# A change to a kernel

A Trainium2 kernel in Tile. Each change is traced through the code before it is run; then its result is given, and at the end why.

## The inputs

From the reference program:

~~~python
D_MODEL = 1024
BATCH = 1
SEQ = 256
DEPTH = 1
D_MIX = D_MODEL
ATT_HEADS = 8
ATT_KV_HEADS = 2
ATT_HEAD_DIM = D_MIX // 16
ATT_WIDTH = ATT_HEADS * ATT_HEAD_DIM
ATT_KV_WIDTH = ATT_KV_HEADS * ATT_HEAD_DIM
WINDOW = 128
MLSTM_HEADS = 4
MLSTM_WIDTH = D_MIX - ATT_WIDTH
MLSTM_HEAD_DIM = MLSTM_WIDTH // MLSTM_HEADS
MLSTM_CHUNK = 64
QK_CONV_WIDTH = 4
IN_COLS = ATT_WIDTH + 2 * ATT_KV_WIDTH + 4 * MLSTM_WIDTH + 2 * MLSTM_HEADS
X_HEADS = 4
X_HEAD_DIM = D_MODEL // X_HEADS
MEM_LEN = 256
D_FF = 2816
FFN_CONV_WIDTH = 3
RMS_EPS = 1e-6
NEG_BIG = -1e30
DEPTH_2 = 2
CHUNK = 64
N_A = max(1, DEPTH_2 // 2)
N_B = DEPTH_2 - N_A
GDN_HEADS = 8
GDN_HEAD_DIM = 128
GDN_WIDTH = GDN_HEADS * GDN_HEAD_DIM
CONV_WIDTH = 4
SB_HEADS = 16
SB_HEAD_DIM = 64
SB_WIDTH = SB_HEADS * SB_HEAD_DIM
Q_BLOCK = 128
EPS = 1e-6
_drawn_inputs = setup_inputs
def setup_inputs(seed=0):
    out = dict(first_inputs(seed))
    for name, value in second_inputs(seed + 1).items():
        if name != "x":
            out[name + "_2"] = value
    return out
def setup_inputs(seed=0):
    import zlib
    import numpy as np
    out = dict(_drawn_inputs(seed))
    spreads = {}
    factors = {'norm_mix_g': 6.434,
     'conv_qk_b': 8.0,
     'attn_sinks': 4.001,
     'norm_xattn_g': 8.0,
     'norm_mem_g': 8.0,
     'norm_ffn_g': 3.789,
     'conv_ffn_b': 5.439,
     'norm_final_g': 2.83,
     'norm_g_2': 8.0,
     'b_ada_2': 2.899,
     'a_log_a_2': 3.215,
     'o_gain_a_2': 8.0,
     'kv_norm_g_2': 8.0,
     'b_ada_kv_2': 8.0,
     'k_gain_2': 8.0,
     'q_gain_b_2': 8.0}
    for name, (base, spread) in spreads.items():
        noise = np.random.default_rng([zlib.crc32(name.encode()), seed]).standard_normal(out[name].shape)
        drawn = base * np.exp(spread * noise) if base else spread * noise
        out[name] = jnp.asarray(drawn.astype(out[name].dtype))
    for name, factor in factors.items():
        out[name] = (out[name] * factor).astype(out[name].dtype)
    return out
~~~

## The kernel

This version passes the check below. Parts that the changes do not touch are left out, as marked.

~~~python
import math
from contextlib import ExitStack
import numpy as np
import concourse.bass as bass
import concourse.tile as tile
from concourse import mybir
from concourse._compat import with_exitstack
F32 = mybir.dt.float32
F32R = mybir.dt.float32r
BF16 = mybir.dt.bfloat16
AF = mybir.ActivationFunctionType
ALU = mybir.AluOpType
AX = mybir.AxisListType
PSUM = bass.MemoryType.PSUM
P = 128
T = 256
D = 1024
KT = 8
# ... lines 19 to 28 left out
def _layout(inp):
# ... lines 30 to 37 left out
    a["wg_m"] = np.ascontiguousarray(w_in[:, 2816:2824].reshape(KT, P, 8).transpose(1, 0, 2))
    w_out = i["w_out"][0]
    a["w_out"] = _chunks(np.concatenate([w_out[:512][perm], w_out[512:]], axis=0))
    a["wq"] = _chunks(i["wq_x"][0])
    a["wkv"] = _chunks(i["wkv_x"][0])
    a["wo"] = _chunks(i["wo_x"][0])
    up = i["w_up"][0]
    up = np.stack([up[:, :DFF].reshape(D, 22, P), up[:, DFF:].reshape(D, 22, P)], axis=2)
    a["w_up"] = _chunks(np.ascontiguousarray(up.reshape(D, 2 * DFF)))
    a["w_down"] = np.ascontiguousarray(
# ... lines 48 to 54 stand in the diff
    a["w_in_a"] = _chunks(np.ascontiguousarray(w_a[:, :4096]))
    a["wg_a"] = np.ascontiguousarray(w_a[:, 4096:].reshape(KT, P, 16).transpose(1, 0, 2))
    a["w_out_a"] = _chunks(i["w_out_a_2"][0])
    a["w_kv"] = _chunks(i["w_kv_2"])
    a["w_in_b"] = _chunks(i["w_in_b_2"][0])
    a["w_out_b"] = _chunks(i["w_out_b_2"][0])
    vec = []
    pos = 0
    def put(name, arr):
        nonlocal pos
        vec.append(np.asarray(arr, np.float32))
# ... lines 66 to 91 left out
    put("a_log", np.tile(i["a_log_a_2"][0][None], (P, 1)))
# ... lines 93 to 100 left out
    tab = []
    pos2 = 0
    def tput(name, arr):
        nonlocal pos2
        tab.append(np.asarray(arr, np.float32).reshape(P, -1))
        n = tab[-1].shape[1]
        _VEC[name] = (pos2, pos2 + n)
        pos2 += n
    tput("ident", np.eye(P))
    tput("ones", np.ones((P, P)))
    tput("bones", (r // 64 == c // 64))
    own = np.where(r >= c, r - c, 1e32)
    prev = np.where(c > r, r + P - c, 1e32)
    tput("dist", np.concatenate([own, prev, own], axis=1))
    tput("le", np.concatenate([(r <= c), np.ones((P, P))], axis=1))
    tput("gt", (r > c))
    tput("nge", -1.0 * (r >= c))
    tput("nones", -np.ones((P, P)))
# ... lines 119 to 126 stand in the diff
    tput("ohc", ohc)
    tput("mgt", np.where(r > c, NEG, 0.0))
    tput("mge", np.where(r >= c, NEG, 0.0))
    a["tab"] = np.ascontiguousarray(np.concatenate(tab, axis=1))
    return a
@with_exitstack
def body(ctx: ExitStack, tc: tile.TileContext, a, out, dbg=None):
    nc = tc.nc
    cp = ctx.enter_context(tc.tile_pool(name="cp", bufs=1))
    wp = ctx.enter_context(tc.tile_pool(name="wp", bufs=3))
    bp = ctx.enter_context(tc.tile_pool(name="bp", bufs=11))
    sp = ctx.enter_context(tc.tile_pool(name="sp", bufs=3))
    pm = ctx.enter_context(tc.tile_pool(name="pm", bufs=3, space=PSUM))
    pq = ctx.enter_context(tc.tile_pool(name="pq", bufs=5, space=PSUM))
    uid = [0]
    def nm(s):
        uid[0] += 1
        return f"{s}{uid[0]}"
    def big(dt=F32, shape=(P, KT, T)):
        return bp.tile(list(shape), dt, tag="big", name=nm("big"))
    def psm():
# ... lines 148 to 160 stand in the diff
    vec = cp.tile(list(a["vec"].shape), F32, name="vec")
    tab = cp.tile(list(a["tab"].shape), F32, name="tab")
    xT = big()
    memT = big()
# ... lines 165 to 171 stand in the diff
    def vr(name):
        s, e = _VEC[name]
        return vec[:, s:e]
    def tb(name, j=0, n=P):
        s = _VEC[name][0]
        return tab[:, s + j * n:s + (j + 1) * n]
    ident = tb("ident")
    ones = tb("ones")
    onec = ones[:, 0:1]
    mk16 = cp.tile([P, 3, P], BF16, name="mk16")
# ... lines 182 to 190 stand in the diff
        for s in (slice(0, h), slice(h, kt)):
            m = s.stop - s.start
            hi = wp.tile([P, m, n], F32R, tag="whi", name=nm("whi"), bufs=4)
            lo = wp.tile([P, m, n], F32R, tag="wlo", name=nm("wlo"), bufs=4)
            S.activation(hi, raw[:, s, :], AF.Copy)
            V.tensor_tensor(lo, raw[:, s, :], hi.bitcast(F32), op=ALU.subtract)
            out += [(hi[:, k, :], lo[:, k, :]) for k in range(m)]
        return out
    def split(src, hi, lo):
        S.activation(hi, src, AF.Copy)
        V.tensor_tensor(lo, src, hi.bitcast(F32), op=ALU.subtract)
    def proj(src, hh, n=2):
        wt = weights(src, KT, n * P)
        ps = psm()
        for k in range(KT):
            whi, wlo = wt[k]
            for m in range(n):
                ms = slice(m * P, (m + 1) * P)
                mm(ps[:, m, :], lhsT=whi[:, ms], rhs=hh[0][:, k, :],
                   start=(k == 0 and m == 0), stop=False, skip_group_check=True)
                mm(ps[:, m, :], lhsT=whi[:, ms], rhs=hh[1][:, k, :],
                   start=False, stop=False, skip_group_check=True)
                mm(ps[:, m, :], lhsT=wlo[:, ms], rhs=hh[0][:, k, :],
                   start=False, stop=(k == KT - 1), skip_group_check=True)
        return ps
    def proj_tok(src, hh):
        wt = weights(src, KT, T)
        ps = psm()
        for k in range(KT):
            whi, wlo = wt[k]
            for t in range(2):
                q = slice(t * P, (t + 1) * P)
                mm(ps[:, t, :], lhsT=hh[0][:, k, q], rhs=whi,
                   start=(k == 0 and t == 0), stop=False, skip_group_check=True)
                mm(ps[:, t, :], lhsT=hh[0][:, k, q], rhs=wlo,
                   start=False, stop=False, skip_group_check=True)
                mm(ps[:, t, :], lhsT=hh[1][:, k, q], rhs=whi,
                   start=False, stop=(k == KT - 1), skip_group_check=True)
        return ps
    def rstd(ss, n, shape=(P, T), tag=None, bufs=1):
        w = int(np.prod(shape[1:]))
        own = None if w in GEN else "rstd%d" % w
# ... lines 233 to 250 stand in the diff
        for k in range(KT):
            t = sm((P, T))
            V.tensor_scalar(t, x[:, k, :], vc(g, k), None, op0=ALU.mult)
            split(t, hi[:, k, :], lo[:, k, :])
        return hi, lo
    def bc2(ap):
# ... lines 257 to 291 stand in the diff
        ps = proj(a["wkv"][c], hm)
        V.tensor_tensor(kxT[:, 2 * c:2 * c + 2, :], ps, bc2(rm), op=ALU.mult)
    ssx = sumsq(xT)
    rx = rstd(ssx, D, tag="rs", bufs=2)
    hx = (big(F32R), big(F32R))
    for k in range(KT):
        t = sm((P, T))
        V.scalar_tensor_tensor(t, xT[:, k, :], vc("g_mix", k), rx, op0=ALU.mult, op1=ALU.mult)
        split(t, hx[0][:, k, :], hx[1][:, k, :])
    m1 = big()
    aqT, akT = m1[:, 0:4, :], m1[:, 4, :]
    av = m1[:, 5, :].rearrange("p (t n) -> p t n", t=2)
    mqk = big()
    m2 = big()
    mv = m2[:, 0:4, :].rearrange("p (t c) n -> p t (c n)", t=2)
    sg = m2[:, 4:8, :]
    for c in range(2):
        ps = proj(a["w_in"][c], hx)
        S.activation(aqT[:, 2 * c:2 * c + 2, :], ps, AF.Copy)
    wt = weights(a["w_in"][2], KT, T)
    ps = psm()
    pv = psq((P, 2, P))
    for k in range(KT):
        whi, wlo = wt[k]
        for i, (w, h) in enumerate(((whi, 0), (whi, 1), (wlo, 0))):
            mm(ps[:, 0, :], lhsT=w[:, 0:P], rhs=hx[h][:, k, :],
               start=(k == 0 and i == 0), stop=(k == KT - 1 and i == 2))
        for t in range(2):
            for i, (w, h) in enumerate(((whi, 0), (wlo, 0), (whi, 1))):
                mm(pv[:, t, :], lhsT=hx[h][:, k, t * P:(t + 1) * P], rhs=w[:, P:2 * P],
                   start=(k == 0 and i == 0 and t == 0), stop=(k == KT - 1 and i == 2),
                   skip_group_check=True)
    S.activation(akT, ps[:, 0, :], AF.Copy)
    S.activation(av, pv, AF.Copy)
    gw = cp.tile([P, KT, 8], F32, name="gw")
    nc.scalar.dma_start(out=gw, in_=a["wg_m"])
# ... lines 328 to 335 stand in the diff
            S.activation(y, ps, AF.Identity, scale=vc(names + str(taps - 1), j), bias=vc(bias, j))
        for s in range(1, taps):
            V.scalar_tensor_tensor(y[:, s:], ps[:, :T - s], vc(names + str(taps - 1 - s), j),
                                   y[:, s:], op0=ALU.mult, op1=ALU.add)
        return y
    for c in range(4):
# ... lines 342 to 354 stand in the diff
            for i, (w, h) in enumerate(((gwh, 0), (gwh, 1), (gwl, 0))):
                mm(pif[:, g, :], lhsT=w[:, k, g * 4:g * 4 + 4], rhs=hx[h][:, k, :],
                   start=(k == 0 and i == 0), stop=(k == KT - 1 and i == 2))
    rows_ = big()
    gi, gf, ge, gB, gG, gm = (rows_[0:4, i, :] for i in range(6))
    gA, gn, rd = gi, gf, ge
    one4 = ones[0:4, 0:1].to_broadcast([4, T])
# ... lines 362 to 375 stand in the diff
        PE.transpose(pac[:, t, :], gA[:, t * P:(t + 1) * P], ident[0:4, 0:4])
    acol = sm((P, 2, 4), "acol")
    V.tensor_copy(acol, pac)
    cat = (big(F32R), big(F32R))
    mx = sm((P, 8, 2), "mx")
    nmx = sm((P, 8, 2), "nmx")
    es = sm((P, 8, 2), "es")
    den = sm((P, 8, 2), "den")
    tscs = [big(F32, (P, 4, 384)) for _ in range(2)]
    tsc = [tscs[h // 4][:, h % 4, :] for h in range(8)]
    for h in range(8):
        j, b = h % 4, (h // 4) * 64
        bs = slice(b, b + 64)
        pss = psq((P, 384))
        mm(pss[:, 0:P], lhsT=aqT[bs, j, 0:P], rhs=akT[bs, 0:P], start=True, stop=True)
        mm(pss[:, P:384], lhsT=aqT[bs, j, P:T], rhs=akT[bs, :], start=True, stop=True)
        V.scalar_tensor_tensor(tsc[h], tb("dist", 0, 384), -8.0 * 2.0 ** -(h + 1), pss,
                               op0=ALU.mult, op1=ALU.add)
        V.tensor_reduce(mx[:, h, 0:1], tsc[h][:, 0:P], axis=AX.X, op=ALU.max)
        V.tensor_reduce(mx[:, h, 1:2], tsc[h][:, P:384], axis=AX.X, op=ALU.max)
    sk = vr("sinks").unsqueeze(2).to_broadcast([P, 8, 2])
# ... lines 397 to 406 stand in the diff
    pos = {}
    for h in [0, 4, 1, 5, 2, 6, 3, 7]:
        j, b = h % 4, (h // 4) * 64
        bs = slice(b, b + 64)
        for n, q in ((0, slice(0, P)), (1, slice(P, 384))):
            V.tensor_scalar(tsc[h][:, q], tsc[h][:, q], den[:, h, n:n + 1], None, op0=ALU.mult)
        pt = psq((P, 384))
        for q in range(3):
            PE.transpose(pt[:, q * P:(q + 1) * P], tsc[h][:, q * P:(q + 1) * P], ident)
        pT = sm((P, 384))
        S.activation(pT, pt, AF.Copy)
        if b == 0:
            pos[j] = psq((P, T))
        po = pos[j]
        mm(po[bs, :], lhsT=av[:, 0, bs], rhs=pT[:, 0:T], start=True, stop=False)
        mm(po[bs, P:T], lhsT=av[:, 1, bs], rhs=pT[:, T:384], start=False, stop=True)
        if b:
            split(po, cat[0][:, j, :], cat[1][:, j, :])
    def onehot(h):
        o = sm((16, P), "oh", bufs=3)
        G.tensor_copy(o, ident[0:16, h:h + 1].to_broadcast([16, P]))
        return o
    pd = psq((4, T))
    for h in range(4):
        pe = psq((P, 384))
        oh = onehot(h)[0:4]
        mm(pe[:, 0:T], lhsT=oh, rhs=gn, start=True, stop=False, skip_group_check=True)
        mm(pe[:, T:384], lhsT=oh, rhs=gn[:, P:T], start=False, stop=False, skip_group_check=True)
# ... lines 435 to 442 stand in the diff
        s2 = sm((P, 384))
        V.scalar_tensor_tensor(s2, pss, 128.0 ** -0.5, W, op0=ALU.mult, op1=ALU.mult)
        pn = psq((P, T))
        hs = slice(h * P, (h + 1) * P)
        mm(pn, lhsT=mv[:, 0, hs], rhs=s2[:, 0:T], start=True, stop=False)
        mm(pn[:, P:T], lhsT=mv[:, 1, hs], rhs=s2[:, T:384], start=False, stop=True)
        oc = tb("ohc", h, 4)
        mm(pd, lhsT=oc, rhs=s2[:, 0:T], start=(h == 0), stop=False)
        mm(pd[:, P:T], lhsT=oc, rhs=s2[:, T:384], start=False, stop=(h == 3))
        V.tensor_tensor(sg[:, h, :], pn, sg[:, h, :], op=ALU.mult)
    S.activation(rd, pd, AF.Abs)
    V.tensor_tensor(rd, rd, gm, op=ALU.max)
    V.reciprocal(rd, rd)
    for h in range(4):
        pb = psq((P, T))
        mm(pb, lhsT=onehot(h)[0:4], rhs=rd, start=True, stop=True)
        t2 = sm((P, T))
        V.tensor_tensor(t2, sg[:, h, :], pb, op=ALU.mult)
        split(t2, cat[0][:, 4 + h, :], cat[1][:, 4 + h, :])
    for c in range(4):
        ps = proj_tok(a["wkv"][4 + c], hm)
        for t in range(2):
            V.tensor_scalar(vx[:, t, c * T:(c + 1) * T], ps[:, t, :], rmc[:, t:t + 1], None, op0=ALU.mult)
    def residual(src, hh, x):
        xn = big()
        for c in range(4):
            ps = proj(src[c], hh)
            V.tensor_tensor(xn[:, 2 * c:2 * c + 2, :], ps, x[:, 2 * c:2 * c + 2, :], op=ALU.add)
# ... lines 471 to 476 stand in the diff
    for c in range(4):
        ps = proj(a["wq"][c], hq)
        V.tensor_tensor(qxT[:, 2 * c:2 * c + 2, :], ps, bc2(rq), op=ALU.mult)
    cat2 = (big(F32R), big(F32R))
    for h in range(4):
        PT = sm((P, 2, T))
        for n in range(2):
            q = slice(n * P, (n + 1) * P)
            pss = psq((P, T))
            for d in range(2):
                mm(pss, lhsT=qxT[:, 2 * h + d, q], rhs=kxT[:, 2 * h + d, :], start=(d == 0), stop=(d == 1))
            m1 = sm((P, 3), "xm", bufs=3)
# ... lines 489 to 495 stand in the diff
            for m in range(2):
                PE.transpose(pt[:, m, :], p[:, m * P:(m + 1) * P], ident)
            S.activation(PT[:, :, q], pt, AF.Copy)
        for d in range(2):
            po = psq((P, T))
            cs = slice(h * 256 + d * P, h * 256 + (d + 1) * P)
            for m in range(2):
                mm(po, lhsT=vx[:, m, cs], rhs=PT[:, m, :], start=(m == 0), stop=(m == 1))
# ... lines 504 to 509 stand in the diff
    ul = [big(F32R) for _ in range(3)]
    for m in range(22):
        ps = proj(a["w_up"][m], hf)
# ... lines 513 to 519 stand in the diff
    x3 = big()
    for m in range(8):
        ps = psm()
        n = 0
        for hf_ in range(2):
            wt = weights(a["w_down"][2 * m + hf_], 11, P)
            for k in range(11):
                whi, wlo = wt[k]
                kk = hf_ * 11 + k
                for w, u in ((whi, uh), (whi, ul), (wlo, uh)):
                    mm(ps[:, 0, :], lhsT=w, rhs=u[kk // 8][:, kk % 8, :], start=(n == 0), stop=(n == 65))
# ... lines 531 to 541 stand in the diff
        V.scalar_tensor_tensor(y0[:, k, :], x3[:, k, :], vc("g_fin", k), r3, op0=ALU.mult, op1=ALU.mult)
    dump("x1", y0)
    def modulated(x, r, mg, sh):
        hi, lo = big(F32R), big(F32R)
        for k in range(KT):
            t = sm((P, T))
            V.scalar_tensor_tensor(t, x[:, k, :], mg[:, k:k + 1], r, op0=ALU.mult, op1=ALU.mult)
            V.tensor_scalar(t, t, sh[:, k:k + 1], None, op0=ALU.add)
            split(t, hi[:, k, :], lo[:, k, :])
        return hi, lo
    ry = rstd(sumsq(y0), D, tag="rs", bufs=2)
    ha = modulated(y0, ry, mg0, sh0)
    gwa = cp.tile([P, KT, 16], F32, name="gwa")
    nc.scalar.dma_start(out=gwa, in_=a["wg_a"])
    gwah = cp.tile([P, KT, 16], F32R, name="gwah")
    gwal = cp.tile([P, KT, 16], F32R, name="gwal")
    split(gwa, gwah, gwal)
    pg = psq((P, 2, 16))
    for t in range(2):
        for k in range(KT):
            for i, (w, h) in enumerate(((gwah, 0), (gwal, 0), (gwah, 1))):
                mm(pg[:, t, :], lhsT=ha[h][:, k, t * P:(t + 1) * P], rhs=w[:, k, :],
                   start=(k == 0 and i == 0), stop=(k == KT - 1 and i == 2))
# ... lines 565 to 602 stand in the diff
    V.tensor_tensor(rows[:, :, 8:16], rn[:, :, 8:16], beta, op=ALU.mult)
    prow = psq((16, 2, P))
    for t in range(2):
        PE.transpose(prow[:, t, :], rows[:, t, :], ident)
    rowT = sm((16, T), "rowT")
    V.tensor_copy(rowT, prow)
    AT_ = [big(F32, (P, 4, 384)) for _ in range(2)]
# ... lines 610 to 633 stand in the diff
        pe = psq((P, 384))
        mm(pe[:, 0:T], lhsT=gt, rhs=g0[:, 0:T], start=True, stop=False, skip_group_check=True)
        mm(pe[:, P:T], lhsT=ones, rhs=g0[:, T:384], start=False, stop=False, skip_group_check=True)
        mm(pe[:, T:384], lhsT=gt, rhs=g0[:, T:384], start=False, stop=False, skip_group_check=True)
# ... lines 638 to 699 stand in the diff
        Y1 = Ys[(2 * h + 1) // GB][:, (2 * h + 1) % GB, :]
        pv = psq((P, 3, P))
        vn = sm((P, 3, P))
        mm(pv[:, 0, :], lhsT=Y0, rhs=bV[:, 0, h, :], start=True, stop=True)
        S.activation(vn[:, 0, :], pv[:, 0, :], AF.Copy)
        mm(pv[:, 1, :], lhsT=U[h][:, P:T], rhs=vn[:, 0, :], start=True, stop=True)
        V.tensor_tensor(vn[:, 1, :], bV[:, 1, h, :], pv[:, 1, :], op=ALU.subtract)
        mm(pv[:, 2, :], lhsT=Y1, rhs=vn[:, 1, :], start=True, stop=True)
        S.activation(vn[:, 2, :], pv[:, 2, :], AF.Copy)
        po = psq((P, T))
        mm(po, lhsT=vn[:, 0, :], rhs=AT[h][:, 0:T], start=True, stop=False)
        mm(po[:, P:T], lhsT=vn[:, 2, :], rhs=AT[h][:, T:384], start=False, stop=True)
        sq = sm((P, T))
        S.activation(sq, po, AF.Square)
        pr = psq((P, T))
        mm(pr, lhsT=ones, rhs=sq, start=True, stop=True)
        r = rstd(pr, 128.0)
        t1 = sm((P, T))
        V.scalar_tensor_tensor(t1, po, vc("o_gain"), r, op0=ALU.mult, op1=ALU.mult)
        V.tensor_tensor(t1, t1, zs[:, h, :], op=ALU.mult)
        split(t1, cat3[0][:, h, :], cat3[1][:, h, :])
    y1 = big()
    for c in range(4):
        ps = proj(a["w_out_a"][c], cat3)
        for m in range(2):
            k = 2 * c + m
# ... lines 726 to 747 stand in the diff
        for c in range(4):
            ps = proj(src[c], hh)
            sq = sm((P, 2, T))
            S.activation(sq, ps, AF.Square)
            pr = psq((P, 2, T))
            mm(pr, lhsT=bones, rhs=sq, start=True, stop=True)
            r = rstd(pr, 64.0, (P, 2, T))
            V.scalar_tensor_tensor(o[:, 2 * c:2 * c + 2, :], ps, vc(gain), r, op0=ALU.mult, op1=ALU.mult)
            if scale is not None:
                V.tensor_scalar(o[:, 2 * c:2 * c + 2, :], o[:, 2 * c:2 * c + 2, :], scale, None, op0=ALU.mult)
        return o
    kb_ = headnorm([a["w_kv"][c] for c in range(4)], hk, "k_gain", None)
    qb_ = headnorm([a["w_in_b"][c] for c in range(4)], hb, "q_gain", 0.125)
    vb = big(F32, (P, 2, D))
# ... lines 762 to 797 stand in the diff
        for m in range(2):
            k = 2 * c + m
            V.scalar_tensor_tensor(o[:, m, :], ps[:, m, :], gt1[:, k:k + 1], y1[:, k, :],
                                   op0=ALU.mult, op1=ALU.add)
        nc.sync.dma_start(out=out[:, 2 * c:2 * c + 2, :], in_=o)
def kernel(**inputs):
# ... lines 804 to 815 left out
~~~

## The check

Each version is built for the chip and then run in the instruction-level simulator with its race detector on. The run must end, and the outputs must be finite and agree with the reference within bounds. A version can fail by a data race, a semaphore race, a deadlock, NaN or inf, wrong values, a read of memory that it has not written, or a refusal by the build. The simulator fills memory that was never written with NaN and refuses most reads of bytes that still belong to an earlier tile. Tile gives a tile its slot at its first write; tiles of one tag take their slots in the order in which the code first writes them, while other ready work may be reordered; a deadlock over slots is found when the kernel is built. The race detector takes semaphore waits and drains, with what follows from them, as order. Queue order serves between TensorE's matmuls and transposes, except in the row-tile case below; on another engine it does not order a compute instruction's write after an earlier compute instruction's read, whatever the distance. It also counts as data races, when nothing orders them, two engines on one PSUM bank and 32-partition quadrant, reads included; two matmuls from different row tiles of one tiling mode into one bank and quadrant; and two Pool instructions in which different Q7 cores both read or both write the same 16 partitions, the cores being counted from each operand's start partition. A wait on an engine's compute instruction covers its earlier compute instructions. Most reads of SBUF or PSUM bytes last written under another tensor's name are refused, padding included.

## Change 1, to the kernel above

~~~diff
--- before.py
+++ after.py
@@ -48,7 +48,7 @@
         i["w_down"][0].reshape(2, 11, P, 8, P).transpose(3, 0, 2, 1, 4).reshape(16, P, 11, P))
     def ada(w):
         n = w.shape[1] // D
-        return w.reshape(4, 2, P, n, D).transpose(3, 0, 2, 1, 4)
+        return w.reshape(KT, P, n, D).transpose(2, 0, 1, 3)
     a["w_ada"] = np.ascontiguousarray(np.concatenate(
         [ada(i["w_ada_2"][0]), ada(i["w_ada_kv_2"]), ada(i["w_ada_2"][1])], axis=0))
     w_a = i["w_in_a_2"][0]
@@ -119,8 +119,10 @@
     lv = []
     for l in range(7):
         b = 1 << l
-        lv.append(((r // (2 * b)) == (c // (2 * b))) & ((r % (2 * b)) < b) & ((c % (2 * b)) >= b))
-    tput("lev", np.concatenate(lv, axis=1))
+        m = ((r // (2 * b)) == (c // (2 * b))) & ((r % (2 * b)) < b) & ((c % (2 * b)) >= b)
+        lv.append(m if l == 0 else m.T)
+    tput("lev0", lv[0])
+    tput("levT", np.concatenate(lv[1:], axis=1))
     ohc = np.zeros((P, 4, 4))
     for h in range(4):
         ohc[:, h, h] = 1.0
@@ -148,13 +150,30 @@
         return pm.tile([P, 2, T], F32, tag="pm", name=nm("pm"))
     def psq(shape=(P, 512)):
         return pq.tile(list(shape), F32, tag="pq", name=nm("pq"))
-    GEN = {256: ("s1", 9), 384: ("s15", 7), 512: ("s2", 5)}
+    GEN = {256: ("s1", 8), 384: ("s15", 6), 512: ("s2", 5)}
     def sm(shape, tag=None, dt=F32, bufs=1):
         if tag is None:
             tag, bufs = GEN[int(np.prod(shape[1:]))]
         return sp.tile(list(shape), dt, tag=tag, name=nm(tag), bufs=bufs)
     V, S, G, PE = nc.vector, nc.scalar, nc.gpsimd, nc.tensor
     mm = PE.matmul
+    SETS = {AF.Exp: "natural_log_exp_and_others", AF.Ln: "natural_log_exp_and_others",
+            AF.Silu: "silu_and_others", AF.Sigmoid: "sigmoid_and_others"}
+    phase = {"set": None, "load": None, "ops": []}
+    NOSYNC = mybir.DependencyInfo(mybir.DependencyClass.NoSync, mybir.DependencyReason.DATA)
+    def act(out, in_, func, **kw):
+        want = SETS.get(func)
+        if want is None:
+            return S.activation(out, in_, func, **kw)
+        if phase["set"] != want:
+            ld = S.preload_act_table_set(want)
+            for p in phase["ops"] or ([phase["load"]] if phase["load"] else []):
+                tc.add_manual_dep(ld.ins, p.ins.name, NOSYNC, reason="table order")
+            phase.update(set=want, load=ld, ops=[])
+        i = S.activation(out, in_, func, **kw)
+        tc.add_manual_dep(i.ins, phase["load"].ins.name, NOSYNC, reason="table order")
+        phase["ops"].append(i)
+        return i
     def dump(name, ap):
         if dbg is not None and name in dbg:
             nc.sync.dma_start(out=dbg[name], in_=ap)
@@ -164,8 +183,6 @@
     memT = big()
     nc.sync.dma_start(out=memT, in_=a["memT"])
     nc.scalar.dma_start(out=vec, in_=a["vec"])
-    nc.scalar.dma_start(out=tab, in_=a["tab"])
-    nc.sync.dma_start(out=xT, in_=a["xT"])
     def vc(name, j=0):
         s = _VEC[name][0]
         return vec[:, s + j:s + j + 1]
@@ -182,9 +199,13 @@
     V.tensor_copy(mk16[:, 0, :], ident)
     V.tensor_copy(mk16[:, 1, :], tb("mgt"))
     V.tensor_copy(mk16[:, 2, :], tb("mge"))
+    tri = cp.tile([P, 2, P], F32R, name="tri")
+    V.tensor_copy(tri[:, 0, :], tb("nge"))
+    V.tensor_copy(tri[:, 1, :], tb("nones"))
+    nge, nones = tri[:, 0, :], tri[:, 1, :]
     id16, mgt16, mge16 = mk16[:, 0, :], mk16[:, 1, :], mk16[:, 2, :]
     def weights(src, kt, n):
-        raw = wp.tile([P, kt, n], F32, tag="raw", name=nm("raw"), bufs=4)
+        raw = wp.tile([P, kt, n], F32, tag="raw", name=nm("raw"), bufs=3)
         nc.sync.dma_start(out=raw, in_=src)
         h = (kt + 1) // 2
         out = []
@@ -233,18 +254,25 @@
         v, y, t = (sm(shape, own and own + x) for x in "vyt")
         r = sm(shape, tag, bufs=bufs) if tag else v
         V.tensor_scalar(v, ss, 1.0 / n, EPS, op0=ALU.mult, op1=ALU.add)
-        S.activation(y, v, AF.Ln)
-        S.activation(y, y, AF.Exp, scale=-0.5)
+        act(y, v, AF.Ln)
+        act(y, y, AF.Exp, scale=-0.5)
         V.tensor_tensor(t, y, y, op=ALU.mult)
         V.scalar_tensor_tensor(t, t, -0.5, v, op0=ALU.mult, op1=ALU.mult)
         V.scalar_tensor_tensor(r, t, 1.5, y, op0=ALU.add, op1=ALU.mult)
         return r
-    def sumsq(x, sq=None):
+    def sumsq(x):
         ss = psq((P, T))
-        for k in range(KT):
-            s = sm((P, T)) if sq is None else sq[:, k, :]
+        acc = sm((P, T), "ssacc", bufs=2)
+        G.tensor_tensor(acc, x[:, 0, :], x[:, 0, :], op=ALU.mult)
+        for k in range(1, KT - 2):
+            s = sm((P, T))
+            G.tensor_tensor(s, x[:, k, :], x[:, k, :], op=ALU.mult)
+            G.tensor_tensor(acc, acc, s, op=ALU.add)
+        mm(ss, lhsT=ones, rhs=acc, start=True, stop=False)
+        for k in (KT - 2, KT - 1):
+            s = sm((P, T))
             S.activation(s, x[:, k, :], AF.Square)
-            mm(ss, lhsT=ones, rhs=s, start=(k == 0), stop=(k == KT - 1))
+            mm(ss, lhsT=ones, rhs=s, start=False, stop=(k == KT - 1))
         return ss
     def gained(x, g):
         hi, lo = big(F32R), big(F32R)
@@ -257,35 +285,41 @@
         return ap.unsqueeze(1).to_broadcast([P, 2, T])
     def ada_gemv(i, bias):
         acc = sm((P, D), "acc")
-        for kk in range(4):
-            raw = wp.tile([P, 2, D], F32, tag="raw", name=nm("raw"), bufs=4)
-            nc.sync.dma_start(out=raw, in_=a["w_ada"][i, kk])
-            for q in range(2):
-                k = kk * 2 + q
-                if k == 0:
-                    V.tensor_scalar(acc, raw[:, q, :], cact[:, 0:1], None, op0=ALU.mult)
-                else:
-                    V.scalar_tensor_tensor(acc, raw[:, q, :], cact[:, k:k + 1], acc,
-                                           op0=ALU.mult, op1=ALU.add)
-        ps = psq((P, 8))
-        for j in range(8):
-            mm(ps[:, j:j + 1], lhsT=acc[:, j * P:(j + 1) * P], rhs=onec,
-               start=(j == 0), stop=True, skip_group_check=True)
+        for k in range(KT):
+            raw = acc if k == 0 else wp.tile([P, D], F32, tag="araw", name=nm("araw"), bufs=2)
+            nc.sync.dma_start(out=raw, in_=a["w_ada"][i, k])
+            G.tensor_tensor(raw, raw, cact[:, k:k + 1].to_broadcast([P, D]), op=ALU.mult)
+            if k:
+                G.tensor_tensor(acc, acc, raw, op=ALU.add)
         o = cp.tile([P, 8], F32, name=nm("mod"))
-        V.tensor_tensor(o, ps, bias, op=ALU.add)
+        for q in range(2):
+            pt = psq((P, 4, P))
+            for j in range(4):
+                PE.transpose(pt[:, j, :], acc[:, (4 * q + j) * P:(4 * q + j + 1) * P], ident)
+            V.tensor_reduce(o[:, 4 * q:4 * q + 4], pt, axis=AX.X, op=ALU.add)
+        V.tensor_tensor(o, o, bias, op=ALU.add)
         return o
     cact = cp.tile([P, 8], F32, name="cact")
-    S.activation(cact, vr("c"), AF.Silu)
-    sqm = big()
-    ssm = sumsq(memT, sqm)
+    act(cact, vr("c"), AF.Silu)
+    nc.scalar.dma_start(out=tab, in_=a["tab"])
+    nc.scalar.dma_start(out=xT, in_=a["xT"])
+    hm = gained(memT, "g_mem")
+    ssm = psq((P, T))
+    sa = sm((P, T), "ssacc", bufs=2)
+    for k in range(KT):
+        if k == 0:
+            S.activation(sa, memT[:, 0, :], AF.Square)
+        else:
+            t = sm((P, T))
+            S.activation(t, memT[:, k, :], AF.Square)
+            V.tensor_tensor(sa, sa, t, op=ALU.add)
+    mm(ssm, lhsT=ones, rhs=sa, start=True, stop=True)
     rm = rstd(ssm, D, tag="rs", bufs=2)
     pc = psq((P, 2))
     for t in range(2):
-        for k in range(KT):
-            mm(pc[:, t:t + 1], lhsT=sqm[:, k, t * P:(t + 1) * P], rhs=onec,
-               start=(k == 0), stop=(k == KT - 1))
+        mm(pc[:, t:t + 1], lhsT=sa[:, t * P:(t + 1) * P], rhs=onec, start=(t == 0), stop=True,
+           skip_group_check=True)
     rmc = rstd(pc, D, (P, 2), tag="rmc")
-    hm = gained(memT, "g_mem")
     kxT = big()
     vx = big(F32, (P, 2, D))
     for c in range(4):
@@ -328,8 +362,8 @@
     gwh = cp.tile([P, KT, 8], F32R, name="gwh")
     gwl = cp.tile([P, KT, 8], F32R, name="gwl")
     split(gw, gwh, gwl)
-    def conv(ps, taps, names, j, bias=None):
-        y = sm((P, T))
+    def conv(ps, taps, names, j, bias=None, out=None):
+        y = sm((P, T)) if out is None else out
         if bias is None:
             S.activation(y, ps, AF.Identity, scale=vc(names + str(taps - 1), j))
         else:
@@ -342,13 +376,13 @@
         ps = proj(a["w_in"][3 + c], hx)
         for m in range(2):
             y = conv(ps[:, m, :], 4, "cqk", 2 * c + m, "cqkb")
-            S.activation(mqk[:, 2 * c + m, :], y, AF.Silu)
+            act(mqk[:, 2 * c + m, :], y, AF.Silu)
     for c in range(2):
         ps = proj_tok(a["w_in"][7 + c], hx)
         S.activation(mv[:, :, c * T:(c + 1) * T], ps, AF.Copy)
     for c in range(2):
         ps = proj(a["w_in"][9 + c], hx)
-        S.activation(sg[:, 2 * c:2 * c + 2, :], ps, AF.Sigmoid)
+        act(sg[:, 2 * c:2 * c + 2, :], ps, AF.Sigmoid)
     pif = psq((4, 2, T))
     for g in range(2):
         for k in range(KT):
@@ -362,14 +396,14 @@
     V.tensor_scalar(gi, pif[:, 0, :], vc("b_g", 0)[0:4], None, op0=ALU.add)
     V.tensor_scalar(gf, pif[:, 1, :], vc("b_g", 1)[0:4], None, op0=ALU.add)
     S.activation(ge, gf, AF.Abs)
-    S.activation(ge, ge, AF.Exp, scale=-1.0)
-    S.activation(ge, ge, AF.Ln, bias=1.0)
+    act(ge, ge, AF.Exp, scale=-1.0)
+    act(ge, ge, AF.Ln, bias=1.0)
     V.scalar_tensor_tensor(ge, gf, 0.0, ge, op0=ALU.min, op1=ALU.subtract)
     V.tensor_tensor_scan(gB, one4, ge, 0.0, op0=ALU.mult, op1=ALU.add)
     V.tensor_tensor(gA, gi, gB, op=ALU.subtract)
     V.tensor_tensor_scan(gG, gA, gA, 0.0, op0=ALU.max, op1=ALU.max)
     V.tensor_tensor(gm, gB, gG, op=ALU.add)
-    S.activation(gm, gm, AF.Exp, scale=-1.0)
+    act(gm, gm, AF.Exp, scale=-1.0)
     V.tensor_scalar(gn, gG, -1.0, None, op0=ALU.mult)
     pac = psq((P, 2, 4))
     for t in range(2):
@@ -397,10 +431,10 @@
     V.scalar_tensor_tensor(nmx, mx, 0.125, sk, op0=ALU.mult, op1=ALU.max)
     V.tensor_tensor(es, sk, nmx, op=ALU.subtract)
     V.tensor_scalar(nmx, nmx, -1.0, None, op0=ALU.mult)
-    S.activation(es, es, AF.Exp)
+    act(es, es, AF.Exp)
     for h in range(8):
         for n, q in ((0, slice(0, P)), (1, slice(P, 384))):
-            S.activation(tsc[h][:, q], tsc[h][:, q], AF.Exp, scale=0.125,
+            act(tsc[h][:, q], tsc[h][:, q], AF.Exp, scale=0.125,
                          bias=nmx[:, h, n:n + 1], accum_out=den[:, h, n:n + 1])
     V.tensor_tensor(den, den, es, op=ALU.add)
     V.reciprocal(den, den)
@@ -435,8 +469,8 @@
         mm(pe[:, 0:P], lhsT=id16, rhs=mgt16, start=False, stop=False, skip_group_check=True)
         mm(pe[:, T:384], lhsT=id16, rhs=mgt16, start=False, stop=True, skip_group_check=True)
         W = sm((P, 384))
-        S.activation(W[:, 0:T], pe[:, 0:T], AF.Exp, bias=acol[:, 0, h:h + 1])
-        S.activation(W[:, T:384], pe[:, T:384], AF.Exp, bias=acol[:, 1, h:h + 1])
+        act(W[:, 0:T], pe[:, 0:T], AF.Exp, bias=acol[:, 0, h:h + 1])
+        act(W[:, T:384], pe[:, T:384], AF.Exp, bias=acol[:, 1, h:h + 1])
         pss = psq((P, 384))
         mm(pss[:, 0:T], lhsT=mqk[:, 4 + h, 0:P], rhs=mqk[:, h, :], start=True, stop=True)
         mm(pss[:, T:384], lhsT=mqk[:, 4 + h, P:T], rhs=mqk[:, h, P:T], start=True, stop=True)
@@ -471,6 +505,11 @@
         return xn
     x1 = residual(a["w_out"], cat, xT)
     dump("x_mix", x1)
+    sh0 = ada_gemv(0, vr("b_ada0")[:, 0:8])
+    sc0 = ada_gemv(1, vr("b_ada0")[:, 8:16])
+    gt0 = ada_gemv(2, vr("b_ada0")[:, 16:24])
+    mg0 = cp.tile([P, 8], F32, name="mg0")
+    V.scalar_tensor_tensor(mg0, sc0, 1.0, vr("g_a"), op0=ALU.add, op1=ALU.mult)
     hq = gained(x1, "g_x")
     rq = rstd(sumsq(x1), D, tag="rs", bufs=2)
     qxT = big()
@@ -489,7 +528,7 @@
             V.tensor_reduce(m1[:, 0:1], pss, axis=AX.X, op=ALU.max)
             V.tensor_scalar(m1[:, 0:1], m1[:, 0:1], -0.0625, None, op0=ALU.mult)
             p = sm((P, T))
-            S.activation(p, pss, AF.Exp, scale=0.0625, bias=m1[:, 0:1], accum_out=m1[:, 1:2])
+            act(p, pss, AF.Exp, scale=0.0625, bias=m1[:, 0:1], accum_out=m1[:, 1:2])
             V.reciprocal(m1[:, 2:3], m1[:, 1:2])
             V.tensor_scalar(p, p, m1[:, 2:3], None, op0=ALU.mult)
             pt = psq((P, 2, P))
@@ -504,6 +543,15 @@
             split(po, cat2[0][:, 2 * h + d, :], cat2[1][:, 2 * h + d, :])
     x2 = residual(a["wo"], cat2, x1)
     dump("x_xattn", x2)
+    shk = ada_gemv(3, vr("b_adakv")[:, 0:8])
+    sck = ada_gemv(4, vr("b_adakv")[:, 8:16])
+    sh1 = ada_gemv(5, vr("b_ada1")[:, 0:8])
+    sc1 = ada_gemv(6, vr("b_ada1")[:, 8:16])
+    gt1 = ada_gemv(7, vr("b_ada1")[:, 16:24])
+    mgk = cp.tile([P, 8], F32, name="mgk")
+    V.scalar_tensor_tensor(mgk, sck, 1.0, vr("g_kv"), op0=ALU.add, op1=ALU.mult)
+    mg1 = cp.tile([P, 8], F32, name="mg1")
+    V.scalar_tensor_tensor(mg1, sc1, 1.0, vr("g_b"), op0=ALU.add, op1=ALU.mult)
     hf = gained(x2, "g_ffn")
     rf = rstd(sumsq(x2), D, tag="rs", bufs=2)
     uh = [big(F32R) for _ in range(3)]
@@ -513,7 +561,7 @@
         p = sm((P, 2, T))
         V.tensor_tensor(p, ps, bc2(rf), op=ALU.mult)
         y = conv(p[:, 0, :], 3, "cff", m, "cffb")
-        S.activation(y, y, AF.Silu)
+        act(y, y, AF.Silu)
         t = sm((P, T))
         G.tensor_tensor(t, y, p[:, 1, :], op=ALU.mult)
         split(t, uh[m // 8][:, m % 8, :], ul[m // 8][:, m % 8, :])
@@ -531,11 +579,6 @@
                     n += 1
         V.tensor_tensor(x3[:, m, :], ps[:, 0, :], x2[:, m, :], op=ALU.add)
     dump("x_ffn", x3)
-    sh0 = ada_gemv(0, vr("b_ada0")[:, 0:8])
-    sc0 = ada_gemv(1, vr("b_ada0")[:, 8:16])
-    gt0 = ada_gemv(2, vr("b_ada0")[:, 16:24])
-    mg0 = cp.tile([P, 8], F32, name="mg0")
-    V.scalar_tensor_tensor(mg0, sc0, 1.0, vr("g_a"), op0=ALU.add, op1=ALU.mult)
     r3 = rstd(sumsq(x3), D, tag="rs", bufs=2)
     y0 = big()
     for k in range(KT):
@@ -565,38 +608,38 @@
     def gc(tag, n=8):
         return sm((P, 2, n), tag)
     beta, ga, gx_, gdec = gc("beta"), gc("ga"), gc("gx_"), gc("gdec")
-    S.activation(beta, pg[:, :, 0:8], AF.Exp, scale=-1.0)
+    act(beta, pg[:, :, 0:8], AF.Exp, scale=-1.0)
     V.tensor_scalar(beta, beta, 1.0, None, op0=ALU.add)
     V.reciprocal(beta, beta)
     dtb = vr("dt_b").unsqueeze(1).to_broadcast([P, 2, 8])
     V.tensor_tensor(ga, pg[:, :, 8:16], dtb, op=ALU.add)
     S.activation(gx_, ga, AF.Abs)
-    S.activation(gx_, gx_, AF.Exp, scale=-1.0)
-    S.activation(gx_, gx_, AF.Ln, bias=1.0)
+    act(gx_, gx_, AF.Exp, scale=-1.0)
+    act(gx_, gx_, AF.Ln, bias=1.0)
     V.scalar_tensor_tensor(ga, ga, 0.0, gx_, op0=ALU.max, op1=ALU.add)
     ea = sm((P, 8), "ea")
-    S.activation(ea, vr("a_log"), AF.Exp)
+    act(ea, vr("a_log"), AF.Exp)
     V.scalar_tensor_tensor(gdec, ga, -1.0, ea.unsqueeze(1).to_broadcast([P, 2, 8]),
                            op0=ALU.mult, op1=ALU.mult)
     qkv = [big(), big(), big()]
     pn = psq((P, 2, 16))
-    for c in range(12):
+    def qkv_chunk(c):
         ps = proj(a["w_in_a"][c], ha)
         for m in range(2):
             j = 2 * c + m
-            y = conv(ps[:, m, :], 4, "ca", j)
             d = qkv[j // 8][:, j % 8, :]
-            S.activation(d, y, AF.Silu)
+            conv(ps[:, m, :], 4, "ca", j, out=d)
             if j < 16:
+                act(d, d, AF.Silu)
                 sq = sm((P, T))
                 G.tensor_tensor(sq, d, d, op=ALU.mult)
                 for t in range(2):
                     mm(pn[:, t, j:j + 1], lhsT=sq[:, t * P:(t + 1) * P], rhs=onec,
-                       start=(t == 0 and j == 0), stop=True, skip_group_check=True)
-    zs = big()
-    for c in range(4):
-        ps = proj(a["w_in_a"][12 + c], ha)
-        S.activation(zs[:, 2 * c:2 * c + 2, :], ps, AF.Silu)
+                       start=(t == 0 and first[0]), stop=True, skip_group_check=True)
+                    first[0] = False
+    first = [True]
+    for c in (4, 5, 6, 7, 0, 1, 2, 3):
+        qkv_chunk(c)
     rn = rstd(pn, 1.0, (P, 2, 16), tag="rn")
     rows = gc("rows", 16)
     V.tensor_scalar(rows[:, :, 0:8], rn[:, :, 0:8], 128.0 ** -0.5, None, op0=ALU.mult)
@@ -610,24 +653,10 @@
     U_ = [big(F32, (P, 4, 384)) for _ in range(2)]
     AT = [AT_[h // 4][:, h % 4, :] for h in range(8)]
     U = [U_[h // 4][:, h % 4, :] for h in range(8)]
-    bV = big(F32, (P, 2, 8, P))
     le = tb("le", 0, 256)
     gt = tb("gt")
     for h in range(8):
-        qT, kT, vT = (qkv[i][:, h, :] for i in range(3))
-        pt = psq((P, 2, P))
-        for t in range(2):
-            PE.transpose(pt[:, t, :], vT[:, t * P:(t + 1) * P], ident)
-        for t in range(2):
-            S.activation(bV[:, t, h, :], pt[:, t, :], AF.Copy, scale=beta[:, t, h:h + 1])
-        kb = sm((P, T))
-        pb = psq((P, T))
-        mm(pb, lhsT=onehot(h), rhs=rowT, start=True, stop=True)
-        qn = sm((P, T))
-        V.tensor_tensor(qn, qT, pb, op=ALU.mult)
-        pb = psq((P, T))
-        mm(pb, lhsT=onehot(8 + h), rhs=rowT, start=True, stop=True)
-        V.tensor_tensor(kb, kT, pb, op=ALU.mult)
+        qT, kT = (qkv[i][:, h, :] for i in range(2))
         g0 = sm((P, 384))
         G.tensor_tensor(g0[:, 0:T], le, gdec[:, 0, h:h + 1].to_broadcast([P, T]), op=ALU.mult)
         G.tensor_tensor(g0[:, T:384], le[:, 0:P], gdec[:, 1, h:h + 1].to_broadcast([P, P]), op=ALU.mult)
@@ -638,62 +667,82 @@
         mm(pe[:, 0:P], lhsT=id16, rhs=mgt16, start=False, stop=False, skip_group_check=True)
         mm(pe[:, T:384], lhsT=id16, rhs=mgt16, start=False, stop=True, skip_group_check=True)
         dec = sm((P, 384))
-        S.activation(dec, pe, AF.Exp)
-        for src, dst in ((kb, U), (qn, AT)):
+        act(dec, pe, AF.Exp)
+        for dst, src, r0 in ((U, kT, 8), (AT, qT, 0)):
+            pb = psq((P, T))
+            mm(pb, lhsT=onehot(r0 + h), rhs=rowT, start=True, stop=True)
+            n = sm((P, T))
+            V.tensor_tensor(n, src, pb, op=ALU.mult)
             ps = psq((P, 384))
-            mm(ps[:, 0:T], lhsT=kT[:, 0:P], rhs=src, start=True, stop=True)
-            mm(ps[:, T:384], lhsT=kT[:, P:T], rhs=src[:, P:T], start=True, stop=True)
+            mm(ps[:, 0:T], lhsT=kT[:, 0:P], rhs=n, start=True, stop=True)
+            mm(ps[:, T:384], lhsT=kT[:, P:T], rhs=n[:, P:T], start=True, stop=True)
             V.scalar_tensor_tensor(dst[h][:, 0:T], ps[:, 0:T], rn[:, 0, 8 + h:9 + h], dec[:, 0:T],
                                    op0=ALU.mult, op1=ALU.mult)
             V.scalar_tensor_tensor(dst[h][:, T:384], ps[:, T:384], rn[:, 1, 8 + h:9 + h], dec[:, T:384],
                                    op0=ALU.mult, op1=ALU.mult)
+    for c in range(8, 12):
+        qkv_chunk(c)
+    act(qkv[2], qkv[2], AF.Silu)
+    bV = big(F32, (P, 2, 8, P))
+    for h in range(8):
+        pt = psq((P, 2, P))
+        for t in range(2):
+            PE.transpose(pt[:, t, :], qkv[2][:, h, t * P:(t + 1) * P], ident)
+        for t in range(2):
+            V.tensor_scalar(bV[:, t, h, :], pt[:, t, :], beta[:, t, h:h + 1], None, op0=ALU.mult)
     NG, GB = 4, 4
-    lev = [tb("lev", l) for l in range(7)]
-    blk = [(h, t) for h in range(8) for t in range(2)]
     X_, Y_ = big(F32, (P, NG, GB, P)), big(F32, (P, NG, GB, P))
     Xs = [X_[:, g] for g in range(NG)]
     Ys = [Y_[:, g] for g in range(NG)]
+    blk = [(h, t) for h in range(8) for t in range(2)]
     def ublk(i):
         h, t = blk[i]
         return U[h][:, 0:P] if t == 0 else U[h][:, T:384]
     for g in range(NG):
         for q in range(GB):
-            t = sm((P, P), "y1", bufs=2)
-            G.tensor_tensor(t, ublk(g * GB + q), lev[0], op=ALU.mult)
+            t = sm((P, P), "y1", bufs=1)
+            G.tensor_tensor(t, ublk(g * GB + q), tb("lev0"), op=ALU.mult)
             G.tensor_tensor(Ys[g][:, q, :], ident, t, op=ALU.subtract)
         px = psq((P, GB, P))
         for q in range(GB):
             PE.transpose(px[:, q, :], Ys[g][:, q, :], ident)
         S.activation(Xs[g], px, AF.Copy)
-    T2_ = [big(F32, (P, 4, GB, P)) for _ in range(3)]
-    for t in T2_:
-        G.memset(t, 0.0)
-    T2 = {(l, i): T2_[(l - 1) // 2][:, (l - 1) % 2 * 2 + i] for l in range(1, 7) for i in range(2)}
+    zs = big()
+    zc = [0]
+    def z_chunk():
+        c = zc[0]
+        if c < 4:
+            ps = proj(a["w_in_a"][12 + c], ha)
+            S.activation(zs[:, 2 * c:2 * c + 2, :], ps, AF.Copy)
+            zc[0] += 1
     for l in range(1, 7):
         b = 1 << l
+        mk = tb("levT", l - 1).unsqueeze(1).to_broadcast([P, GB, P])
+        t2s, pys, pxs = {}, {}, {}
         for g in range(NG):
-            W = sm((P, GB, P))
+            pt = psq((P, GB, P))
             for q in range(GB):
-                G.tensor_tensor(W[:, q, :], ublk(g * GB + q), lev[l], op=ALU.mult)
-            def fh(ap, half):
-                return ap.rearrange("p (n two b) -> p n two b", two=2, b=b)[:, :, half, :]
-            pt = psq((P, GB, 64))
+                mm(pt[:, q, :], lhsT=ublk(g * GB + q), rhs=Xs[g][:, q, :], start=True, stop=True)
+            t2s[g] = sm((P, GB, P))
+            V.tensor_tensor(t2s[g], pt, mk, op=ALU.mult)
+        for g in range(NG):
+            if l < 6:
+                px = psq((P, GB, P))
+                for q in range(GB):
+                    mm(px[:, q, :], lhsT=Ys[g][:, q, :], rhs=t2s[g][:, q, :], start=True, stop=True)
+                xv, pv = (v.rearrange("p g (n two b) -> p (g n) two b", two=2, b=b)[:, :, 0, :]
+                          for v in (Xs[g], px))
+            py = psq((P, GB, P))
             for q in range(GB):
-                mm(pt[:, q, :], lhsT=W[:, q, :], rhs=fh(Xs[g][:, q, :], 0), start=True, stop=True)
-            t2 = T2[l, g % 2]
-            S.activation(t2.rearrange("p g (n two b) -> p (g n) two b", two=2, b=b)[:, :, 0, :],
-                         pt.rearrange("p g (n b) -> p (g n) b", b=b), AF.Copy)
-            py = psq((P, GB, 64))
-            for q in range(GB):
-                mm(py[:, q, :], lhsT=t2[:, q, :], rhs=fh(Ys[g][:, q, :], 1), start=True, stop=True)
+                mm(py[:, q, :], lhsT=t2s[g][:, q, :], rhs=Ys[g][:, q, :], start=True, stop=True)
             if l < 6:
-                px = psq((P, GB, 64))
-                for q in range(GB):
-                    mm(px[:, q, :], lhsT=Ys[g][:, q, :], rhs=fh(t2[:, q, :], 0), start=True, stop=True)
-                xv = Xs[g].rearrange("p g (n two b) -> p (g n) two b", two=2, b=b)[:, :, 0, :]
-                V.tensor_tensor(xv, xv, px.rearrange("p g (n b) -> p (g n) b", b=b), op=ALU.subtract)
-            yv = Ys[g].rearrange("p g (n two b) -> p (g n) two b", two=2, b=b)[:, :, 1, :]
-            V.tensor_tensor(yv, yv, py.rearrange("p g (n b) -> p (g n) b", b=b), op=ALU.subtract)
+                V.tensor_tensor(xv, xv, pv, op=ALU.subtract)
+            yv, pv = (v.rearrange("p g (n two b) -> p (g n) two b", two=2, b=b)[:, :, 1, :]
+                      for v in (Ys[g], py))
+            V.tensor_tensor(yv, yv, pv, op=ALU.subtract)
+    for _ in range(4):
+        z_chunk()
+    act(zs, zs, AF.Silu)
     cat3 = (big(F32R), big(F32R))
     for h in range(8):
         Y0 = Ys[(2 * h) // GB][:, (2 * h) % GB, :]
@@ -726,22 +775,13 @@
             V.scalar_tensor_tensor(y1[:, k, :], ps[:, m, :], gt0[:, k:k + 1], y0[:, k, :],
                                    op0=ALU.mult, op1=ALU.add)
     dump("x_gdn", y1)
-    shk = ada_gemv(3, vr("b_adakv")[:, 0:8])
-    sck = ada_gemv(4, vr("b_adakv")[:, 8:16])
-    sh1 = ada_gemv(5, vr("b_ada1")[:, 0:8])
-    sc1 = ada_gemv(6, vr("b_ada1")[:, 8:16])
-    gt1 = ada_gemv(7, vr("b_ada1")[:, 16:24])
-    mgk = cp.tile([P, 8], F32, name="mgk")
-    V.scalar_tensor_tensor(mgk, sck, 1.0, vr("g_kv"), op0=ALU.add, op1=ALU.mult)
-    mg1 = cp.tile([P, 8], F32, name="mg1")
-    V.scalar_tensor_tensor(mg1, sc1, 1.0, vr("g_b"), op0=ALU.add, op1=ALU.mult)
     r1 = rstd(sumsq(y1), D, tag="rs", bufs=2)
     hk = modulated(y1, r1, mgk, shk)
     hb = modulated(y1, r1, mg1, sh1)
     zb = big()
     for c in range(4):
         ps = proj(a["w_in_b"][4 + c], hb)
-        S.activation(zb[:, 2 * c:2 * c + 2, :], ps, AF.Silu)
+        act(zb[:, 2 * c:2 * c + 2, :], ps, AF.Silu)
     bones = tb("bones")
     def headnorm(src, hh, gain, scale):
         o = big()
@@ -762,36 +802,48 @@
     for c in range(4):
         ps = proj_tok(a["w_kv"][4 + c], hk)
         S.activation(vb[:, :, c * T:(c + 1) * T], ps, AF.Copy)
-    nge, nones = tb("nge"), tb("nones")
     cat4 = (big(F32R), big(F32R))
-    for h in range(16):
-        j, b = h // 2, (h % 2) * 64
-        bs = slice(b, b + 64)
-        pl = psq((P, 384))
-        mm(pl[:, 0:T], lhsT=kb_[bs, j, 0:P], rhs=qb_[bs, j, :], start=True, stop=False, skip_group_check=True)
-        mm(pl[:, T:384], lhsT=kb_[bs, j, P:T], rhs=qb_[bs, j, P:T], start=False, stop=False, skip_group_check=True)
-        mm(pl[:, 0:P], lhsT=id16, rhs=mge16, start=False, stop=False, skip_group_check=True)
-        mm(pl[:, T:384], lhsT=id16, rhs=mge16, start=False, stop=True, skip_group_check=True)
-        e = sm((P, 384))
-        S.activation(e, pl, AF.Abs)
-        S.activation(e, e, AF.Exp, scale=-1.0)
-        S.activation(e, e, AF.Ln, bias=1.0)
-        spl = sm((P, 384))
-        V.scalar_tensor_tensor(spl, pl, 0.0, e, op0=ALU.max, op1=ALU.add)
-        mm(pl[:, 0:T], lhsT=nge, rhs=spl[:, 0:T], start=False, stop=False, skip_group_check=True)
-        mm(pl[:, P:T], lhsT=nones, rhs=spl[:, T:384], start=False, stop=False, skip_group_check=True)
-        mm(pl[:, T:384], lhsT=nge, rhs=spl[:, T:384], start=False, stop=True, skip_group_check=True)
-        w = sm((P, 384))
-        S.activation(w, pl, AF.Exp)
-        if b == 0:
-            po = psq((P, T))
-        vs = slice(h * 64, (h + 1) * 64)
-        mm(po[bs, :], lhsT=vb[:, 0, vs], rhs=w[:, 0:T], start=True, stop=False)
-        mm(po[bs, P:T], lhsT=vb[:, 1, vs], rhs=w[:, T:384], start=False, stop=True)
-        if b:
-            t1 = sm((P, T))
-            V.tensor_tensor(t1, po, zb[:, j, :], op=ALU.mult)
-            split(t1, cat4[0][:, j, :], cat4[1][:, j, :])
+    for j in range(8):
+        pa = psq((P, 2, T))
+        pb = psq((P, 2, P))
+        for i in range(2):
+            bs = slice(i * 64, i * 64 + 64)
+            mm(pa[:, i, :], lhsT=kb_[bs, j, 0:P], rhs=qb_[bs, j, :], start=(i == 0), stop=False, skip_group_check=True)
+            mm(pb[:, i, :], lhsT=kb_[bs, j, P:T], rhs=qb_[bs, j, P:T], start=(i == 0), stop=False, skip_group_check=True)
+        mk = mge16.unsqueeze(1).to_broadcast([P, 2, P])
+        mm(pa[:, :, 0:P], lhsT=id16, rhs=mk, start=False, stop=False, skip_group_check=True)
+        mm(pb, lhsT=id16, rhs=mk, start=False, stop=False, skip_group_check=True)
+        em = big(F32, (P, 2, 768))
+        e, m = em[:, 0, :], em[:, 1, :]
+        V.tensor_scalar(m[:, 0:512], pa, 0.0, None, op0=ALU.max)
+        V.tensor_scalar(m[:, 512:768], pb, 0.0, None, op0=ALU.max)
+        V.scalar_tensor_tensor(e[:, 0:512], m[:, 0:512], -2.0, pa, op0=ALU.mult, op1=ALU.add)
+        V.scalar_tensor_tensor(e[:, 512:768], m[:, 512:768], -2.0, pb, op0=ALU.mult, op1=ALU.add)
+        act(e, e, AF.Exp)
+        act(e, e, AF.Ln, bias=1.0)
+        G.tensor_tensor(m, m, e, op=ALU.add)
+        sp2 = big(F32R, (P, 2, 768))
+        shi, slo = sp2[:, 0, :], sp2[:, 1, :]
+        S.activation(shi, m, AF.Copy)
+        V.tensor_tensor(slo, m, shi.bitcast(F32), op=ALU.subtract)
+        for last, x in ((False, shi), (True, slo)):
+            xa = x[:, 0:512].rearrange("p (i t) -> p i t", i=2)
+            xb = x[:, 512:768].rearrange("p (i t) -> p i t", i=2)
+            mm(pa, lhsT=nge, rhs=xa, start=False, stop=False, skip_group_check=True)
+            mm(pa[:, :, P:T], lhsT=nones, rhs=xb, start=False, stop=last, skip_group_check=True)
+            mm(pb, lhsT=nge, rhs=xb, start=False, stop=last, skip_group_check=True)
+        w = e
+        act(w[:, 0:512], pa, AF.Exp)
+        act(w[:, 512:768], pb, AF.Exp)
+        po = psm()[:, 0, :]
+        for i in range(2):
+            bs = slice(i * 64, i * 64 + 64)
+            vs = slice((2 * j + i) * 64, (2 * j + i + 1) * 64)
+            mm(po[bs, :], lhsT=vb[:, 0, vs], rhs=w[:, i * T:(i + 1) * T], start=True, stop=False)
+            mm(po[bs, P:T], lhsT=vb[:, 1, vs], rhs=w[:, 512 + i * P:512 + (i + 1) * P], start=False, stop=True)
+        t1 = sm((P, T))
+        V.tensor_tensor(t1, po, zb[:, j, :], op=ALU.mult)
+        split(t1, cat4[0][:, j, :], cat4[1][:, j, :])
     for c in range(4):
         ps = proj(a["w_out_b"][c], cat4)
         o = sm((P, 2, T))
~~~

### Trace

1. Hunks, in order.
- `ada`: host layout of `w_ada` becomes [i, k, P, D].
- `lev` is split into `lev0` and `levT`, the latter transposed.
- `GEN`: s1 9 to 8, s15 7 to 6. New `act` with table preloads and NoSync edges.
- The DMAs of `tab` and `xT` are removed after `vec`.
- New `tri` tile (F32R) is copied from `tab`. `raw` bufs go 4 to 3.
- `rstd` uses `act`. `sumsq` sums on Pool, with tag `ssacc`.
- `ada_gemv` is rewritten with tags `acc`, `araw`. `tab` and `xT` are now loaded after `cact`. `ssm` and `pc` come from `sa`.
- `conv` gets `out`. Many activations go through `act`.
- The ada calls move to after `x1` and `x2`.
- GDN: `qkv_chunk`, reordered chunks, `bV` later, inversion rewritten, `zs` Silu at the end.
- Stick-breaking: two heads share `pa`/`pb`; `em`, `sp2` are `big`; `po` comes from `psm`.

2. `ada` shapes. `w.reshape(KT, P, n, D).transpose(2, 0, 1, 3)` gives [n, KT, P, D], so `a["w_ada"][i, k]` is [P, D], row k*128+p at partition p. It is multiplied by `cact[:, k:k+1]`. The old form had the same row map, (kk, q) to k = 2kk+q. Agreement.

3. `ada_gemv` values. At k = 0 `raw` is `acc` itself: the DMA writes it and Pool scales it in place. For k = 1 to 7 `araw` is scaled and added. Each transpose puts acc[p, j*128+c] at pt[c, j, p], and the reduction over p gives o[c, j]. `pt` is 4*128 fp32, 2 KiB, one bank. The sum matches the old ones-column product. Pool reads only SBUF there.

4. Who writes `tab` before its first read? The old lines were `nc.scalar.dma_start(out=vec, in_=a["vec"])` followed by `nc.scalar.dma_start(out=tab, in_=a["tab"])`. The diff deletes the second. Next in the new body come the definitions of `vc`, `vr`, `tb`, then `ident = tb("ident")`, which is only a slice of `tab`, then `mk16 = cp.tile([P, 3, P], BF16, name="mk16")`. Next, at body level and not inside any function, comes `V.tensor_copy(mk16[:, 0, :], ident)`, followed by copies of `tb("mgt")`, `tb("mge")`, and the new `V.tensor_copy(tri[:, 0, :], tb("nge"))` and `tb("nones")`. That makes five VectorE reads of `tab`.

5. Could a write of `tab` stand between? Between the `tab` allocation and these copies the printed lines write only `memT` and `vec`. The listing leaves nothing out in that span beyond lines standing in the diff. The only DMA into `tab` is now after `act(cact, vr("c"), AF.Silu)`, below the definitions of `weights`, `sumsq` and `ada_gemv`. Dependencies follow the order in which the code writes the accesses. So the five copies are reads with no earlier writer, and the later DMA must wait behind them as a write after read; reordering cannot put the load first. The copies meet a tile that has had no write and, by the slot rule, no slot. The bytes are unwritten. This fault holds on every schedule and sits among the first instructions.

6. What it would corrupt if it were not refused: `id16`, `mgt16`, `mge16` feed mask matmuls, and `nge`, `nones` feed the stick-breaking sums; with NaN fill every such PSUM tile is NaN. The read comes before that consequence.

7. `xT` moved too. Its first read is `sumsq(xT)` after the `wkv` projections, later than its DMA. It is a `big` tile; the first writes in code order are memT, xT, then `hm`. Closed by `nc.scalar.dma_start(out=xT, in_=a["xT"])` standing before `gained(memT, "g_mem")`.

8. `sumsq`: `acc` takes k = 0, the loop k = 1 to 5, and ScalarE squares take 6 and 7. `start=True` is on the `acc` product, `stop` on k = 7. All eight are covered. The memory version sums all eight into `sa`; `pc` columns t = 0, 1 each get one product, the second with `start=False` on cleared bits, so it overwrites. Right.

9. `qkv_chunk` order is 4..7, then 0..3, so j = 8..15, 0..7. `first[0]` is true for t = 0 of j = 8 only; it is set False inside the t loop, after t = 0. Other columns of `pn` find clear bits and overwrite. `rn` is read after all sixteen columns. V chunks 8..11 skip the norm, and one Silu covers `qkv[2]` before its transposes. Closed by `act(qkv[2], qkv[2], AF.Silu)`.

10. Inversion. The product of `ublk` transposed with X, masked by the transposed level, gives the off-diagonal block. `pxs` and `pys` are unused. At l < 6, px and py are both issued before X and Y are updated, so each uses old Y. The update halves match the old ones, `[:, :, 0, :]` for X and `[:, :, 1, :]` for Y. Four s2 tiles are alive out of five. No fault seen.

11. Stick-breaking scores. `pa = psq((P, 2, T))` is 512 fp32, exactly one bank. For i = 0, `kb_[bs, j, 0:P]` starts at partition 0 with 64 rows; for i = 1 it starts at partition 64. Both write 128 output partitions, all four quadrants, of the same bank. Issue order is pa0, pb0, pa1, pb1, all on TensorE. Is there an order from pa0 to pa1? The Trainium skill's PSUM page says that different row tiles may not access one bank at the same time and that software must synchronise them; queue order does not serve between different row tiles of one tiling mode in one bank and quadrant. No wait that covers pa0 stands between pa0 and pa1. The old code gave each head its own `pl`. `pb` has the same pair. So a second fault exists, a PSUM race, but it is in the last block of the kernel.

12. The softplus there: m = max(x, 0), e = x - 2m = -|x|, then Ln(1+Exp(e)) + m. Right. `nge` products with hi and lo are F32R against F32R. `mge16` broadcast to [P, 2, P] fits `pa[:, :, 0:P]`. `po` rows for i = 0, 1 are column tiles with K = 128. No fault.

13. Weighing. The certain and earliest fault is the read of `tab` by the mk16 and tri copies before its only write. The row-tile race on `pa`/`pb` follows much later in the run. The builder might turn the slotless read into a refusal, but the lines show a read of unwritten memory. Forecast: failure by a read of never-written memory, with the PSUM race behind it.

Verdict before the run: it reads memory that it has not written, or goes out of bounds (chance of passing: 3 in 100).

### Result

The version read memory that it had not written, or went out of bounds.

~~~text
RuntimeError: Attempt to read data for sbuf tensor tab_74 (id: 7) accessed memory that's uninitialized
~~~

## Why change 1 failed

Another version passed the same check. Against the failing version (the hunks that bear on the fault; one other is left out):

~~~diff
--- before.py
+++ after.py
@@ -183,6 +183,8 @@
     memT = big()
     nc.sync.dma_start(out=memT, in_=a["memT"])
     nc.scalar.dma_start(out=vec, in_=a["vec"])
+    nc.scalar.dma_start(out=tab, in_=a["tab"])
+    nc.scalar.dma_start(out=xT, in_=a["xT"])
     def vc(name, j=0):
         s = _VEC[name][0]
         return vec[:, s + j:s + j + 1]
@@ -301,8 +303,6 @@
         return o
     cact = cp.tile([P, 8], F32, name="cact")
     act(cact, vr("c"), AF.Silu)
-    nc.scalar.dma_start(out=tab, in_=a["tab"])
-    nc.scalar.dma_start(out=xT, in_=a["xT"])
     hm = gained(memT, "g_mem")
     ssm = psq((P, T))
     sa = sm((P, T), "ssacc", bufs=2)
@@ -803,13 +803,15 @@
         ps = proj_tok(a["w_kv"][4 + c], hk)
         S.activation(vb[:, :, c * T:(c + 1) * T], ps, AF.Copy)
     cat4 = (big(F32R), big(F32R))
-    for j in range(8):
+    for j, par in [(j, par) for j in range(0, 8, 2) for par in range(2)]:
+        bs = slice(par * 64, par * 64 + 64)
         pa = psq((P, 2, T))
         pb = psq((P, 2, P))
         for i in range(2):
-            bs = slice(i * 64, i * 64 + 64)
-            mm(pa[:, i, :], lhsT=kb_[bs, j, 0:P], rhs=qb_[bs, j, :], start=(i == 0), stop=False, skip_group_check=True)
-            mm(pb[:, i, :], lhsT=kb_[bs, j, P:T], rhs=qb_[bs, j, P:T], start=(i == 0), stop=False, skip_group_check=True)
+            mm(pa[:, i, :], lhsT=kb_[bs, j + i, 0:P], rhs=qb_[bs, j + i, :],
+               start=(i == 0), stop=False, skip_group_check=True)
+            mm(pb[:, i, :], lhsT=kb_[bs, j + i, P:T], rhs=qb_[bs, j + i, P:T],
+               start=(i == 0), stop=False, skip_group_check=True)
         mk = mge16.unsqueeze(1).to_broadcast([P, 2, P])
         mm(pa[:, :, 0:P], lhsT=id16, rhs=mk, start=False, stop=False, skip_group_check=True)
         mm(pb, lhsT=id16, rhs=mk, start=False, stop=False, skip_group_check=True)
~~~

The message reports a read of `tab_74` while it is uninitialized. It names no instruction; the reader is likely one of the five VectorE copies.

Change 1 deletes `nc.scalar.dma_start(out=tab, in_=a["tab"])` after the load of `vec` and sets it after `act(cact, vr("c"), AF.Silu)`. Between the two places, at body level, stand `V.tensor_copy(mk16[:, 0, :], ident)`, the copies of `tb("mgt")` and `tb("mge")`, and the new `tri` copies of `tb("nge")` and `tb("nones")`. All read `tab`. No printed line there writes it.

The rule comes from the code and from how Tile works: it tracks dependencies from the accesses as the program is traced. A read with no earlier writer has no write to wait for, and the later DMA counts as a write after those reads.

The three `mk16` copies also stand in the kernel before the change, protected there by the earlier load. The repair puts the load back before them and drops the late one. That cures the fault: each copy now has a writer to wait for.

A chip would be harmed too, by the code (not run): `mk16` and `tri` would take whatever SBUF held and are not refilled, so the mask matmuls and the `nge`/`nones` sums would use it.

The trace in hindsight. The forecast was right. Steps 4 and 5 decided it, by finding five reads of `tab` ahead of its only load.

Step 5 says "by the slot rule, no slot"; the run reached a read of a placed tensor, `tab_74`, so the tile had an address. That also settles step 13's doubt about a build refusal.

Step 11 says the race is "in the last block of the kernel"; the `w_out_b` projection loop follows it.

Step 11's row-tile race, `bs` at 0 and 64 into one `pa`, was not reached by this run. The passing version does not have it: both `i` of a bank share one `bs`.

No step rested on left-out lines.

To carry over. When a change moves a load later in a Tile kernel, list every read of that tile between the old place and the new one, following slices such as `ident = tb("ident")` to the instructions that use them.
